# A change to a kernel

A Trainium2 kernel in raw Bass. Each change is traced through the code before it is run; then its result is given, and at the end why.

## The inputs

From the reference program:

~~~python
D_MODEL = 1024
BATCH = 1
SEQ = 256
DEPTH = 2
GRID_W = 64
CTX_LEN = 256
D_MIX = D_MODEL
CONF_W = D_MIX // 4
SCONV_W = D_MIX // 4
LRU_W = D_MIX // 2
MIX_HEAD_DIM = 64
MIX_HEADS = D_MIX // MIX_HEAD_DIM
CONF_K = 31
SCONV_K = 3
LRU_CONV_K = 4
CONF_PAD = ((CONF_K - 1) // 2, (CONF_K - 1) // 2)
SCONV_PAD = ((SCONV_K - 1) // 2, (SCONV_K - 1) // 2)
LRU_PAD = (LRU_CONV_K // 2, LRU_CONV_K - 1 - LRU_CONV_K // 2)
LRU_HEAD_DIM = 64
LRU_HEADS = LRU_W // LRU_HEAD_DIM
LRU_C = 8.0
D_FF = ((8 * D_MODEL // 3 + 127) // 128) * 128
N_EXPERTS = 8
TOP_K = 2
N_DENSE = (DEPTH + 1) // 2
N_MOE = DEPTH // 2
EPS = 1e-6
SPLITS = (CONF_W, 2 * CONF_W, 2 * CONF_W + SCONV_W, 2 * CONF_W + 2 * SCONV_W,
          2 * CONF_W + 3 * SCONV_W, 2 * CONF_W + 3 * SCONV_W + LRU_W)
W_IN_COLS = 2 * CONF_W + 3 * SCONV_W + 2 * LRU_W
C_X_START = SPLITS[4]
C_X_END = SPLITS[5]
kernel_name = 'hybrid_conformer_shortconv_rglru_moe_dit'
~~~

The reference program's inputs, by name, type and shape:

~~~text
x: float32 [1, 256, 1024]
c: float32 [1, 1024]
ctx: float32 [1, 256, 1024]
c_ctx: float32 [1024]
w_mod: float32 [2, 1024, 6144]
b_mod: float32 [2, 6144]
g_norm1: float32 [2, 1024]
g_norm2: float32 [2, 1024]
w_in: float32 [2, 1024, 2304]
conf_w: float32 [2, 31, 256]
conf_b: float32 [2, 256]
conf_ln_g: float32 [2, 256]
conf_ln_b: float32 [2, 256]
sconv_w: float32 [2, 3, 256]
lru_conv_w: float32 [2, 4, 512]
lru_conv_b: float32 [2, 512]
lru_wa: float32 [2, 2, 8, 64, 64]
lru_ba: float32 [2, 2, 512]
lru_wx: float32 [2, 2, 8, 64, 64]
lru_bx: float32 [2, 2, 512]
lru_lam: float32 [2, 2, 512]
g_mix: float32 [2, 1024]
w_out: float32 [2, 1024, 1024]
ffn_w1: float32 [1, 1024, 2816]
ffn_w3: float32 [1, 1024, 2816]
ffn_w2: float32 [1, 2816, 1024]
router_w: float32 [1, 1024, 8]
router_b: float32 [1, 8]
moe_w1: float32 [1, 8, 1024, 2816]
moe_w3: float32 [1, 8, 1024, 2816]
moe_w2: float32 [1, 8, 2816, 1024]
g_final: float32 [1024]
~~~

## The kernel

This version passes the check below. Parts that the changes do not touch are left out, as marked.

~~~python
import concourse.bass as bass
from concourse import mybir
from contextlib import ExitStack
F32 = mybir.dt.float32
F32R = mybir.dt.float32r
I32 = mybir.dt.int32
U32 = mybir.dt.uint32
ALU = mybir.AluOpType
ACT = mybir.ActivationFunctionType
AXX = mybir.AxisListType.X
P = 128
D = 1024
KD = D // P
NC = 256
NX = 256
# ... lines 16 to 18 left out
DFF = 2816
KF = DFF // P
KG = KF // 2
NE = 8
CAP = 128
MORE = 3
TURNS = NE + MORE + 1
# ... lines 26 to 29 left out
CW = 2048
RAW = 5
SPL = 3
WIN_ORDER = [0, 1, 4, 3, 2, 5, 6, 7, 8]
NWIN, NWOUT = 9, 4
UP, DOWN = 2 * KF // 2, KF // 2
PER_EXPERT = UP + DOWN
# ... lines 37 to 39 left out
E_SLOT = [s for n in (5, 5, 4, 5, 5, 4, 5) for s in range(n)]
assert len(E_SLOT) == PER_EXPERT and max(E_SLOT) < RAW
GATHER = UP + 4
UPC = [(m, 2 * q, 2, 1024 * g, 1024) for g in range(2) for m in range(2) for q in range(4)]
UPC += [c for m in range(2) for c in ((m, 0, 4, 2048, 512), (m, 4, 4, 2048, 512), (m, 0, 8, 2560, 256))]
assert len(UPC) == UP
PARTS = 6
W1_FIRST, W3_FIRST = (0, 8, 16), (4, 12, 19)
SILU_AT = {0: 3, 1: 3, 2: 11, 3: 11, 4: 18, 5: 19}
# ... lines 49 to 58 stand in the diff
    for name, rows in parts:
        COL[name] = row
        out.append((name, row, rows))
        row += rows
    return out, row
TABLES, COLS = [], 0
for _n, _parts in enumerate([
# ... lines 66 to 77 left out
class Count:
    def __init__(self, marks):
        self.n, self.marks, self.again = 0, marks, False
    def __call__(self, *name):
        self.n += 1
        if name and not self.again:
            assert name not in self.marks
            self.marks[name] = self.n
        return 1
SPLIT = [("w_in", 0, c) for c in WIN_ORDER] + [("w_out", 0, c) for c in range(NWOUT)]
# ... lines 88 to 100 left out
    chunks = [("x", 0), ("x", 1)] + [("mod", 0, j) for j in range(NORM1)] + SPLIT[:SPL]
# ... lines 102 to 106 left out
POS = {c: n for n, c in enumerate(CHUNKS)}
def width(c):
    return KG * P if c[0] == "down" else CW
def program(nc, a, out, known, marks):
    def at(*name):
        return known[name] if known else 1
    ctx = ExitStack()
    with ctx:
        def sem(name):
            return ctx.enter_context(nc.semaphore(name))
        cursor = [-(-nc.sbuf_base // 64) * 64]
        def sb(name, shape, dt=F32):
            size = 4
            for s in shape[1:]:
                size *= s
            t = nc.alloc_sbuf_tensor_at(name, shape, dt, offset=cursor[0])
            cursor[0] += -(-size // 32) * 32
            return t
        ident = sb("ident", [P, P])
# ... lines 126 to 138 left out
        raw = sb("raw", [P, RAW, CW])
        w_hi = sb("w_hi", [P, SPL, CW], F32R)
        w_lo = sb("w_lo", [P, SPL, CW], F32R)
        gates_at = cursor[0]
# ... lines 143 to 146 left out
        area = cursor[0]
# ... lines 148 to 158 left out
        cursor[0] = area
# ... lines 160 to 163 left out
        cursor[0] = rest
        rows_sb = sb("rows_sb", [P, 4, P])
        cursor[0] = rest
        f_hi = sb("f_hi", [P, KG, T], F32R)
        f_lo = sb("f_lo", [P, KG, T], F32R)
        cursor[0] = area
        hT = sb("hT", [P, KD, NX])
        ht_hi = sb("ht_hi", [P, 2, D], F32R)
        ht_lo = sb("ht_lo", [P, 2, D], F32R)
        sel = sb("sel", [P, 2, CAP], F32R)
        selT = sb("selT", [P, NX], F32R)
# ... lines 175 to 181 left out
        y_lo = sb("y_lo", [P, D], F32R)
# ... lines 183 to 186 left out
        top = sb("top", [P, 2, 8])
# ... lines 188 to 192 left out
        comb = sb("comb", [P, 2, TURNS])
        pos = sb("pos", [P, 2, TURNS])
        pos1 = sb("pos1", [P, 2, 1])
        cw1 = sb("cw1", [P, 2, 1])
        warm = sb("warm", [P, 1])
        slot_w = sb("slot_w", [P, 1])
        full = sb("full", [P, NE])
# ... lines 200 to 211 stand in the diff
        fo = sb("fo", [P, 2, D])
        bank = [ctx.enter_context(nc.psum_tensor(f"bank{i}", [P, 512], F32)) for i in range(8)]
        MOD, STAT = bank[6], bank[7]
        pe_done, act_done, dve_done, pool_done = sem("pe_done"), sem("act_done"), sem("dve_done"), sem("pool_done")
        table_in, gate_in, rout_in, stored = sem("table_in"), sem("gate_in"), sem("rout_in"), sem("stored")
# ... lines 217 to 222 stand in the diff
            arrived[c] = level[n % RAW]
        e_arrived, e_level = [], [0] * RAW
        for j in range(PER_EXPERT):
            e_level[E_SLOT[j]] += 16
            e_arrived.append(e_level[E_SLOT[j]])
# ... lines 228 to 249 left out
        def weights(c):
# ... lines 251 to 256 left out
                return a["w_out"][l].rearrange("(k p) c -> p k c", p=P)[:, :, 256 * c[2]:256 * c[2] + 256]
            if c[0] == "down":
                w = a["ffn_w2"][0].rearrange("(k p) c -> p k c", p=P)
                return w[:, KG * l:KG * l + KG, P * c[2]:P * c[2] + P]
# ... lines 261 to 266 stand in the diff
            if l == 0 and j < NORM1:
                return bank[j % 6][:, 0:256]
            return STAT[:, 0:256] if j % 2 else MOD[:, 256:512]
        def evacuated(c):
# ... lines 271 to 286 left out
        def _(sp):
            def load(c):
                n = POS[c]
                slot = raw[:, n % RAW, :]
                if n >= RAW:
                    sp.wait_ge(free_sem(CHUNKS[n - RAW]), at(*free_name(CHUNKS[n - RAW])))
                if c[0] == "up":
                    dst = slot.rearrange("p (k w c) -> p k w c", k=KD, w=2)
                    f = P * (KG * c[1] + c[2])
                    for w, name in enumerate(("ffn_w1", "ffn_w3")):
                        src = a[name][0].rearrange("(k p) c -> p k c", p=P)[:, :, f:f + P]
                        sp.dma_start(dst[:, :, w, :], src).then_inc(raw_in[n % RAW], 16)
                else:
                    k = {"x": 2, "down": KG}.get(c[0], KD)
                    dst = slot[:, 0:width(c)].rearrange("p (k c) -> p k c", k=k)
                    sp.dma_start(dst, weights(c)).then_inc(raw_in[n % RAW], 16)
            def gate_weights(l):
                for w, name in enumerate(("lru_wa", "lru_wx")):
                    for d in range(2):
                        src = a[name][l, d].rearrange("(t u) i j -> u i t j", u=2)
                        for u in range(2):
                            half = slice(64 * u, 64 * u + 64)
                            sp.dma_start(G[half, 8 * d + 4 * w:8 * d + 4 * w + 4, half], src[u])\
                              .then_inc(gate_in, 16)
            for n, (parts, _, _) in enumerate(TABLES):
                for name, row, rows in parts:
                    src = a[name]
# ... lines 314 to 321 left out
            for c in CHUNKS[2 + NORM1:]:
                if c == ("up", 0, 5):
                    sp.wait_ge(pe_done, at("gate", 0, 7))
                    gate_weights(1)
                load(c)
            def expert_chunk(e, j):
                slot = raw[:, E_SLOT[j], :]
                if j < UP:
                    m, k0, nk, c0, nc_ = UPC[j]
                    src = a[("moe_w1", "moe_w3")[m]][0].rearrange("e (k p) c -> (e k) p c", p=P)
                    src = src[bass.ds(e * KD + k0, nk), :, c0:c0 + nc_]
                    sp.dma_start(slot.rearrange("p (k c) -> p k c", k=nk), src.rearrange("k p c -> p k c"))\
                      .then_inc(exp_in[E_SLOT[j]], 16)
                else:
                    src = a["moe_w2"][0].rearrange("e (k p) c -> (e k) p c", p=P)
                    src = src[bass.ds(e * KF + 2 * (j - UP), 2), :, :]
                    sp.dma_start(slot.rearrange("p (k c) -> p k c", k=2), src.rearrange("k p c -> p k c"))\
# ... lines 339 to 345 stand in the diff
                elif before < SPL:
# ... lines 347 to 374 stand in the diff
                    chunks(after, 0, SPL, (NE + 1 + r) * K)
                sp.nop()
            sp.wait_ge(fin_dve, at("fin_out"))
            sp.dma_start(out[0].rearrange("(t p) c -> p t c", p=P), fo[:, :, :]).then_inc(stored, 16)
            sp.wait_ge(stored, 16)
        @block.gpsimd
        def _(pool):
            def own():
                if pool_n.n:
                    pool.wait_ge(pool_done, pool_n.n)
            for m, v in ((ident, 0.0), (ones_d, 1.0 / D), (eps, EPS)):
                own()
                nc.gpsimd.memset(m[:, :], v).then_inc(pool_done, pool_n())
            own()
            nc.gpsimd.affine_select(out=ident[:, :], in_=ident[:, :], compare_op=ALU.not_equal, fill=1.0, base=0,
                                    pattern=[[-1, P]], channel_multiplier=1).then_inc(pool_done, pool_n("ident"))
# ... lines 391 to 407 left out
            for l in range(2):
# ... lines 409 to 420 left out
                nc.gpsimd.affine_select(out=view, in_=view, compare_op=ALU.not_equal, fill=1.0, base=0,
                                        pattern=[[-2, KD], [-1, 2], [0, 64]], channel_multiplier=1)\
                    .then_inc(pool_done, pool_n("spread", l))
            pool.wait_ge(pe_done, at("mm", ORD[("w_out", 1, NWOUT - 1)]))
            own()
            nc.gpsimd.memset(one[:, :], 1.0).then_inc(pool_done, pool_n())
            own()
            nc.gpsimd.memset(all1[:, :], 1.0).then_inc(pool_done, pool_n())
            own()
            nc.gpsimd.memset(before[:, :], 1.0).then_inc(pool_done, pool_n())
            own()
            nc.gpsimd.iota(iota_s[:, :], pattern=[[1, CAP]], base=0, channel_multiplier=0,
                           allow_small_or_imprecise_dtypes=True).then_inc(pool_done, pool_n())
            own()
            nc.gpsimd.iota(iota_e[:, :], pattern=[[1, NE]], base=0, channel_multiplier=0,
                           allow_small_or_imprecise_dtypes=True).then_inc(pool_done, pool_n())
# ... lines 437 to 442 stand in the diff
        @block.tensor
        def _(pe):
            def mm(dst, lhsT, rhs, first, last):
                return nc.tensor.matmul(dst, lhsT, rhs, start=first, stop=last)
            def split_mm(dst, w, x, first, last):
                mm(dst, w[0], x[0], first, False)
                mm(dst, w[0], x[1], False, False)
                return mm(dst, w[1], x[0], False, last)
            pe.wait_ge(table_in, 16 * sum(len(parts) for parts, _, _ in TABLES))
            pe.wait_ge(pool_done, at("ident"))
            for n, (_, rows, _) in enumerate(TABLES):
                i = nc.tensor.transpose(STAT[:, P * n:P * n + rows], rows_sb[0:rows, n, :], ident[0:rows, 0:rows])
            i.then_inc(pe_done, pe_n("tables"))
# ... lines 456 to 607 left out
            for t in range(2):
# ... lines 609 to 611 left out
                i.then_inc(pe_done, pe_n("ht", t))
# ... lines 613 to 618 left out
            i.then_inc(pe_done, pe_n("rank"))
            Kd, Ka = at("per_expert", "dve"), at("per_expert", "act")
            def gather(name, part):
                src, b = ((ht_hi, 6), (ht_lo, 0))[part]
                for k in range(KD):
                    for t in range(2):
# ... lines 625 to 645 stand in the diff
                    i.then_inc(pe_done, pe_n("e_turn", p))
                def up(j):
                    m, k0, nk, c0, nc_ = UPC[j]
                    s = j % SPL
                    pe.wait_ge(dve_done, at("next_lo", j) - Kd + de if j < SPL else at("e_lo", j) + de)
                    for kk in range(nk):
                        for o in range(0, nc_, 512):
                            n = min(512, nc_ - o)
                            at_ = nc_ * kk + o
                            i = split_mm(bank[2 * m + (c0 + o) // 512 % 2][:, 0:n],
                                         (hc_hi[:, k0 + kk, :], hc_lo[:, k0 + kk, :]),
# ... lines 657 to 662 stand in the diff
                        pe.wait_ge(act_done, at("e_silu", 2 * W1_FIRST.index(j) - 1) + ae)
                    if j == W3_FIRST[0]:
# ... lines 665 to 675 stand in the diff
                            mm(bank[6][:, 256:257], sel[:, t, :].bitcast(F32), cw1[:, t, :], t == 0, t == 1)
# ... lines 677 to 686 stand in the diff
                    for kk in range(2):
                        k = 2 * (j - UP) + kk
                        for half in range(2):
                            cols = slice(D * kk + 512 * half, D * kk + 512 * half + 512)
                            i = split_mm(bank[4 + half][:, :], (hd_hi[:, k, :], hd_lo[:, k, :]),
                                         (w_hi[:, s, cols], w_lo[:, s, cols]), k == 0, k == KF - 1)
# ... lines 693 to 699 stand in the diff
                    if j == GATHER + 1:
                        gather("next_gather", 1)
# ... lines 702 to 715 stand in the diff
                with pe.If(left > 0):
                    expert(r + NE)
                pe.nop()
            pe.wait_ge(fin_dve, at("last_y"))
            for half in range(2):
                back(4 * half, fin_pe, fpe_n, "last_back")
# ... lines 722 to 732 left out
        def _(act):
# ... lines 734 to 886 left out
            for t in range(2):
                act.wait_ge(pe_done, at("ht", t))
                for half in range(2):
                    nc.scalar.activation(ht_hi[:, t, 512 * half:512 * half + 512], bank[2 * t + half][:, :], ACT.Copy)\
                        .then_inc(act_done, act_n("ht_hi", t, half))
            act.wait_ge(dve_done, at("gap"))
            nc.scalar.activation(pr[:, :, 1], pr[:, :, 0], ACT.Exp).then_inc(act_done, act_n("gap_exp"))
            Kp, Kd, Ka = (at("per_expert", x) for x in ("pe", "dve", "act"))
            def e_hi(j, shift, level, name):
                act.wait_ge(exp_in[E_SLOT[j]], e_arrived[j] + level)
                if name != "first_hi":
                    act.wait_ge(pe_done, at("e_mm", (j - SPL) % PER_EXPERT) + shift)
                nc.scalar.activation(w_hi[:, j % SPL, :], raw[:, E_SLOT[j], :], ACT.Copy)\
                    .then_inc(act_done, act_n(name, j))
            def gathered(shift, which, part, name):
                act.wait_ge(pe_done, at(which, part) + shift)
                dst, b = ((hc_hi, 6), (hc_lo, 0))[part]
                for half in range(2):
# ... lines 905 to 911 stand in the diff
                def hd_high(p):
                    n = part_cols(p) // P
                    act.wait_ge(pe_done, at("e_turn", p) + pp)
                    nc.scalar.activation(hd_hi[:, 4 * p:4 * p + n, :],
                                         bank[6 + p % 2][:, 0:n * P].rearrange("p (k c) -> p k c", c=CAP), ACT.Copy)\
                        .then_inc(act_done, act_n("e_hd_hi", p))
                for j in range(PER_EXPERT):
                    n = j + SPL
                    act.wait_ge(pe_done, at("e_mm", j) + pp)
                    if j == PER_EXPERT - 1:
                        act.wait_ge(dve_done, at("e_slot_w") + de)
                        for half in range(2):
                            nc.scalar.activation(y_hi[:, 512 * half:512 * half + 512], bank[4 + half][:, :], ACT.Copy,
                                                 scale=slot_w[:, :]).then_inc(act_done, act_n("e_y_hi", half))
                    if n < PER_EXPERT:
                        e_hi(n, pp, turn_no * e_level[E_SLOT[n]], "e_hi")
                    else:
                        n -= PER_EXPERT
                        e_hi(n, pp, (turn_no + 1) * e_level[E_SLOT[n]], "next_hi")
                    if j == SEL_AT:
                        act.wait_ge(pe_done, at("e_turned") + pp)
                        nc.scalar.activation(selT[:, :], bank[6][:, 0:NX], ACT.Copy)\
                            .then_inc(act_done, act_n("e_selT"))
                    for p in parts_at(TURN_AT, j - 1):
                        hd_high(p)
                    for p in parts_at(SILU_AT, j):
                        if p >= 2:
# ... lines 939 to 944 stand in the diff
                e_hi(j, 0, 0, "first_hi")
# ... lines 946 to 955 stand in the diff
                with act.If(left > 0):
                    expert(r + NE)
                act.nop()
            act.wait_ge(fin_pe, at("fin_ms"))
            nc.scalar.activation(rs[:, 0:NX], bank[5][:, 0:NX], ACT.Sqrt, bias=eps[:, :])\
# ... lines 961 to 966 left out
        def _(dve):
            V = nc.vector
            def own(back=0):
                dve.wait_ge(dve_done, dve_n.n - back)
# ... lines 971 to 1284 left out
            for t in range(2):
                V.scalar_tensor_tensor(comb[:, t, 0:NE], oh[:, 1, t, :], pr[:, t, 3:4], comb[:, t, 0:NE],
                                       ALU.mult, ALU.add).then_inc(dve_done, dve_n())
            dve.wait_ge(pe_done, at("rank"))
            V.scalar_tensor_tensor(pos[:, :, 0:NE], MOD[:, RANK:RANK + 2 * NE].rearrange("p (t e) -> p t e", t=2), 1.0,
                                   mask[:, :, :], ALU.add, ALU.mult).then_inc(dve_done, dve_n())
            own()
# ... lines 1292 to 1308 stand in the diff
                    dve.wait_ge(act_done, at("ht_hi", t, half))
# ... lines 1310 to 1317 stand in the diff
                for t in range(2):
                    V.tensor_scalar(sel[:, t, :], iota_s[:, :], pos1[:, t, :], None, ALU.is_equal)\
                        .then_inc(dve_done, dve_n(*((name,) if t else ())))
            def e_low(j, shift, high, name):
                dve.wait_ge(act_done, at(high, j) + shift)
                V.tensor_tensor(w_lo[:, j % SPL, :], raw[:, E_SLOT[j], :], w_hi[:, j % SPL, :].bitcast(F32),
                                ALU.subtract).then_inc(dve_done, dve_n(name, j))
            def add_back(d, done, level, count, name):
                dve.wait_ge(done, level)
                V.scalar_tensor_tensor(xT[:, d, NC:T],
# ... lines 1328 to 1334 stand in the diff
                    dve.wait_ge(act_done, at("e_hd_hi", p) + ae)
                    V.tensor_tensor(hd_lo[:, 4 * p:4 * p + n, :],
                                    bank[6 + p % 2][:, 0:n * P].rearrange("p (k c) -> p k c", c=CAP),
                                    hd_hi[:, 4 * p:4 * p + n, :].bitcast(F32), ALU.subtract)\
                        .then_inc(dve_done, dve_n("e_hd", p))
                for j in range(PER_EXPERT):
                    n = j + SPL
                    dve.wait_ge(pe_done, at("e_mm", j) + pp)
                    if j == PER_EXPERT - 1:
                        for half in range(2):
                            cols = slice(512 * half, 512 * half + 512)
                            dve.wait_ge(act_done, at("e_y_hi", half) + ae)
                            V.scalar_tensor_tensor(y_lo[:, cols], bank[4 + half][:, :], slot_w[:, :],
                                                   y_hi[:, cols].bitcast(F32), ALU.mult, ALU.subtract)\
                                .then_inc(dve_done, dve_n("e_y", half))
                    if 1 <= j <= KD // 2:
                        for d in (2 * j - 2, 2 * j - 1):
                            add_back(d, pe_done, at("e_back", d // 4) + pp,
                                     lambda *name: (dve_done, dve_n(*name)), "e_add")
                    if j == SEL_AT + 1:
                        dve.wait_ge(dve_done, at("e_end") - Kd + de)
                        dve.wait_ge(act_done, at("e_selT") + ae)
                        V.tensor_copy(slot_w[:, :], bank[6][:, 256:257]).then_inc(dve_done, dve_n("e_slot_w"))
                    for p in parts_at(HID_AT, j):
                        w = part_cols(p)
                        dve.wait_ge(act_done, at("e_silu", p) + ae)
                        if p >= 2:
# ... lines 1362 to 1367 stand in the diff
                        e_low(n, ae, "e_hi", "e_lo")
# ... lines 1369 to 1393 stand in the diff
                    expert(r + NE)
                dve.nop()
            V.memset(warm[:, :], 0.0).then_inc(fin_dve, fdve_n("last_y"))
            for d in range(KD):
# ... lines 1398 to 1402 left out
            V.reciprocal(rs[:, 0:NX], rs[:, 0:NX]).then_inc(fin_dve, fdve_n())
# ... lines 1404 to 1415 left out
def build(nc, shapes, known):
    aps = {n: nc.dram_tensor(f"in_{n}", shape, F32, kind="ExternalInput").ap() for n, shape in shapes.items()}
    out = nc.dram_tensor("out_0", (1, NX, D), F32, kind="ExternalOutput").ap()
    marks = {}
# ... lines 1420 to 1427 left out
    marks = build(bacc.Bacc("TRN2", target_bir_lowering=False, num_devices=1), shapes, None)
# ... lines 1429 to 1432 left out
~~~

## The check

Each version is built for the chip and then run in the instruction-level simulator with its race detector on. The run must end, and the outputs must be finite and agree with the reference within bounds. A version can fail by a data race, a semaphore race, a deadlock, NaN or inf, wrong values, a read of memory that it has not written, or a refusal by the build. The simulator fills memory that was never written with NaN and refuses most reads of bytes that still belong to an earlier tile.

## Change 1, to the kernel above

~~~diff
--- before.py
+++ after.py
@@ -49,10 +49,20 @@
 HID_AT = {0: 7, 1: 7, 2: 15, 3: 15, 4: 20, 5: 21}
 TURN_AT = {0: 8, 1: 9, 2: 16, 3: 17, 4: 22, 5: 23}
 SEL_AT, PICK_AT = 5, UP
+XCAP = 32
+XGROUP = P // XCAP
+X_SILU_AT = {0: 3, 1: 11, 2: 18}
+X_HID_AT = {0: 7, 1: 15, 2: 21}
+X_TURN_AT = {0: (12, 6), 1: (20, 6), 2: (24, 1)}
+Y_X = 2
 def part_cols(p):
     return 512 if p < PARTS - 1 else 256
 def parts_at(where, j):
-    return [p for p in range(PARTS) if where[p] == j]
+    return [p for p in where if where[p] == j]
+def x_place(kt):
+    if kt < 16:
+        return 2 * (kt // 8) + kt % 2, kt % 8 // 2
+    return (4, kt - 16) if kt < 20 else (5, kt - 20)
 COL = {}
 def table(parts):
     row, out = 0, []
@@ -200,12 +210,32 @@
         rev = sb("rev", [P, NE])
         again = sb("again", [P, 2, 8])
         again_i = sb("again_i", [P, 2, 8], I32)
+        key = sb("key", [P, NE])
+        skey = sb("skey", [P, NE])
+        thr = sb("thr", [P, NE])
+        cap = sb("cap", [P, NE])
+        order_u = sb("order_u", [P, NE], U32)
+        order_f = sb("order_f", [P, TURNS])
+        order_i = sb("order_i", [P, TURNS], I32)
+        col_i = sb("col_i", [P, TURNS], I32)
+        slot_wx = sb("slot_wx", [P, 1])
+        gm = sb("gm", [P, XGROUP])
+        selTx = sb("selTx", [P, XGROUP, NX])
         assert cursor[0] <= nc.sbuf_usable_end, cursor[0]
         cursor[0] = gates_at
         one = sb("one", [1, P])
         before = sb("before", [P, P])
         all1 = sb("all1", [P, P])
         iota_s = sb("iota_s", [P, CAP])
+        iota_x = sb("iota_x", [P, P])
+        sel_x = sb("sel_x", [P, 2, P], F32R)
+        hcx = sb("hcx", [P, KD, XCAP])
+        hidx = sb("hidx", [P, 256])
+        gsx = sb("gsx", [P, 256])
+        y_x = sb("y_x", [P, 256])
+        assert cursor[0] <= gates_at + 16 * P * 4, cursor[0]
+        cursor[0] = area
+        hdx = sb("hdx", [P, 6, P])
         cursor[0] = area
         fq = sb("fq", [P, KD, NX])
         fy = sb("fy", [P, KD, NX])
@@ -217,6 +247,7 @@
         raw_in = [sem(f"raw_in{s}") for s in range(RAW)]
         exp_in = [sem(f"exp_in{s}") for s in range(RAW)]
         fin_dve, fin_act, fin_pe = sem("fin_dve"), sem("fin_act"), sem("fin_pe")
+        x_dve, x_act, x_pe = sem("x_dve"), sem("x_act"), sem("x_pe")
         arrived, level = {}, [0] * RAW
         for n, c in enumerate(CHUNKS):
             level[n % RAW] += 32 if c[0] == "up" else 16
@@ -261,6 +292,7 @@
             return (a["ctx"] if l == 0 else a["x"])[0].rearrange("(t p) c -> p t c", p=P)
         pe_n, act_n, dve_n, pool_n = (Count(marks) for _ in range(4))
         fpe_n, fact_n, fdve_n = (Count(marks) for _ in range(3))
+        xpe_n, xact_n, xdve_n = (Count(marks) for _ in range(3))
         LOGIT, RANK = 256, 288
         BACK = (2, 3, 6, 7)
         def mod_rows(l, j):
@@ -339,7 +371,7 @@
                       .then_inc(exp_in[E_SLOT[j]], 16)
             K = at("per_expert", "dve")
             last = {E_SLOT[j]: j for j in range(PER_EXPERT)}
-            def slot_free(j, shift):
+            def slot_free(j, shift, top):
                 before = max([i for i in range(j) if E_SLOT[i] == E_SLOT[j]], default=None)
                 if before is None:
                     sp.wait_ge(dve_done, at("e_lo", last[E_SLOT[j]]) - K + shift)
@@ -347,28 +379,40 @@
                     sp.wait_ge(dve_done, at("next_lo", before) - K + shift)
                 else:
                     sp.wait_ge(dve_done, at("e_lo", before) + shift)
-            def chunks(e, j0, j1, shift):
+                if top:
+                    sp.wait_ge(x_pe, at("x_mm", last[E_SLOT[j]] if before is None else before))
+            def chunks(e, j0, j1, shift, top=False):
                 for j in range(j0, j1):
-                    slot_free(j, shift)
+                    slot_free(j, shift, top)
                     expert_chunk(e, j)
+            def expert_of(turn):
+                return sp.value_load(order_i[0:1, bass.ds(turn, 1)], min_val=0, max_val=NE - 1)
             for c in CHUNKS[-RAW:]:
                 sp.wait_ge(free_sem(c), at(*free_name(c)))
             sp.wait_ge(pe_done, at("mm", ORD[("w_out", 1, NWOUT - 1)]))
             sp.dma_start(rw[:, :, :], a["router_w"][0].rearrange("(k p) e -> p k e", p=P)).then_inc(rout_in, 16)
             sp.dma_start(rb[:, :], a["router_b"]).then_inc(rout_in, 16)
+            sp.wait_ge(dve_done, at("order"))
+            e = expert_of(0)
             for j in range(RAW):
-                expert_chunk(0, j)
+                expert_chunk(e, j)
             sp.wait_ge(dve_done, at("first_lo", SPL - 1))
-            with sp.Fori(0, NE - 1, 1) as e:
-                chunks(e, RAW, PER_EXPERT, e * K)
-                chunks(e + 1, 0, RAW, (e + 1) * K)
-            chunks(NE - 1, RAW, PER_EXPERT, (NE - 1) * K)
+            chunks(e, RAW, PER_EXPERT, 0, True)
+            e = expert_of(1)
+            chunks(e, 0, RAW, K, True)
+            with sp.Fori(1, NE - 1, 1) as turn:
+                e = expert_of(turn)
+                chunks(e, RAW, PER_EXPERT, turn * K)
+                e = expert_of(turn + 1)
+                chunks(e, 0, RAW, (turn + 1) * K)
+            e = expert_of(NE - 1)
+            chunks(e, RAW, PER_EXPERT, (NE - 1) * K)
             sp.wait_ge(dve_done, at("again"))
-            e = sp.value_load(again_i[0:1, 1, 0:1], min_val=0, max_val=NE - 1)
+            e = expert_of(NE)
             chunks(e, 0, SPL, NE * K)
             with sp.Fori(0, MORE, 1) as r:
-                e = sp.value_load(again_i[0:1, 1, bass.ds(r, 1)], min_val=0, max_val=NE - 1)
-                after = sp.value_load(again_i[0:1, 1, bass.ds(r + 1, 1)], min_val=0, max_val=NE - 1)
+                e = expert_of(NE + r)
+                after = expert_of(NE + 1 + r)
                 left = sp.value_load(again_i[0:1, 0, bass.ds(r, 1)], min_val=0, max_val=NE)
                 with sp.If(left > 0):
                     chunks(e, SPL, PER_EXPERT, (NE + r) * K)
@@ -437,6 +481,23 @@
             own()
             nc.gpsimd.affine_select(out=before[:, :], in_=before[:, :], compare_op=ALU.is_gt, fill=0.0, base=0,
                                     pattern=[[1, P]], channel_multiplier=-1).then_inc(pool_done, pool_n("routing"))
+            own()
+            nc.gpsimd.memset(thr[:, :], 8.0 * (CAP + 1) - 0.5).then_inc(pool_done, pool_n())
+            own()
+            nc.gpsimd.memset(cap[:, :], float(CAP)).then_inc(pool_done, pool_n())
+            own()
+            nc.gpsimd.memset(gm[:, :], 0.0).then_inc(pool_done, pool_n())
+            own()
+            nc.gpsimd.memset(thr[:, 0:1], 8.0 * (CAP + XCAP + 1) - 0.5).then_inc(pool_done, pool_n())
+            own()
+            nc.gpsimd.memset(cap[:, 0:1], float(CAP + XCAP)).then_inc(pool_done, pool_n())
+            for g in range(XGROUP):
+                own()
+                nc.gpsimd.memset(gm[XCAP * g:XCAP * g + XCAP, g:g + 1], 1.0).then_inc(pool_done, pool_n())
+                own()
+                nc.gpsimd.iota(iota_x[:, XCAP * g:XCAP * g + XCAP], pattern=[[1, XCAP]], base=CAP, channel_multiplier=0,
+                               allow_small_or_imprecise_dtypes=True)\
+                    .then_inc(pool_done, pool_n(*(("caps",) if g == XGROUP - 1 else ())))
             for nothing in (y_hi, y_lo, selT):
                 own()
                 nc.gpsimd.memset(nothing[:, :].bitcast(F32), 0.0).then_inc(pool_done, pool_n(*(("no_y",) if nothing is selT else ())))
@@ -625,21 +686,73 @@
                         i = mm(bank[b + k // 4][:, P * (k % 4):P * (k % 4) + P],
                                src[:, t, P * k:P * k + P], sel[:, t, :], t == 0, t == 1)
                 i.then_inc(pe_done, pe_n(name, part))
-            def back(d0, done, count, name):
+            def back(d0, done, count, name, top=False):
                 for d in range(d0, d0 + 4):
                     dst = bank[BACK[d // 2]][:, 256 * (d % 2):256 * (d % 2) + 256]
                     mm(dst, y_hi[:, P * d:P * d + P], selT[:, :], True, False)
-                    i = mm(dst, y_lo[:, P * d:P * d + P], selT[:, :], False, True)
+                    i = mm(dst, y_lo[:, P * d:P * d + P], selT[:, :], False, not top)
+                    if top:
+                        i = mm(dst, y_x[:, P * (d % 2):P * (d % 2) + P], selTx[:, d // 2, :], False, True)
                 i.then_inc(done, count(name, d0 // 4))
-            def expert(turn_no):
+            def x_mm(j):
+                slot = raw[:, E_SLOT[j], :]
+                pe.wait_ge(exp_in[E_SLOT[j]], e_arrived[j])
+                if j < UP:
+                    m, k0, nk, c0, nc_ = UPC[j]
+                    bw = 256 if nc_ == 1024 else P
+                    col = P if nc_ == 256 else 0
+                    if j in W1_FIRST[1:]:
+                        pe.wait_ge(x_act, at("x_silu", W1_FIRST.index(j) - 1))
+                    if j in W3_FIRST[1:]:
+                        pe.wait_ge(x_dve, at("x_hid", W3_FIRST.index(j) - 1))
+                    for kk in range(nk):
+                        for g in range(nc_ // bw):
+                            o = nc_ * kk + bw * g
+                            i = mm(bank[4 + m][XCAP * g:XCAP * g + XCAP, col:col + bw], hcx[:, k0 + kk, :],
+                                   slot[:, o:o + bw], k0 + kk == 0, k0 + kk == KD - 1)
+                else:
+                    for kk in range(2):
+                        k = 2 * (j - UP) + kk
+                        u, place = x_place(k)
+                        pe.wait_ge(x_act, at("x_hd", u // 2))
+                        for g in range(XGROUP):
+                            o = D * kk + 256 * g
+                            i = mm(bank[Y_X][XCAP * g:XCAP * g + XCAP, 0:256], hdx[:, u, XCAP * place:XCAP * place + XCAP],
+                                   slot[:, o:o + 256], k == 0, k == KF - 1)
+                i.then_inc(x_pe, xpe_n("x_mm", j))
+            def x_turn(n, b):
+                pe.wait_ge(x_dve, at("x_hid", n))
+                if b == 6:
+                    pe.wait_ge(dve_done, at("e_hd", 2 * n))
+                for t in range(2):
+                    i = nc.tensor.transpose(bank[b][:, P * t:P * t + P], hidx[:, P * t:P * t + P], ident[:, :])
+                i.then_inc(x_pe, xpe_n("x_turn", n))
+            def x_sel():
+                for t in range(2):
+                    mm(bank[7][:, 256:257], sel_x[:, t, :].bitcast(F32), cw1[:, t, :], t == 0, t == 1)
+                for t in range(2):
+                    i = nc.tensor.transpose(bank[7][:, P * t:P * t + P], sel_x[:, t, :].bitcast(F32), ident[:, :])
+                i.then_inc(x_pe, xpe_n("x_turned"))
+            def x_gather():
+                pe.wait_ge(x_dve, at("x_sel"))
+                for k in range(KD):
+                    for n, (src, t) in enumerate([(ht_hi, 0), (ht_hi, 1), (ht_lo, 0), (ht_lo, 1)]):
+                        i = mm(bank[Y_X][:, XCAP * k:XCAP * k + XCAP], src[:, t, P * k:P * k + P],
+                               sel_x[:, t, 0:XCAP], n == 0, n == 3)
+                i.then_inc(x_pe, xpe_n("x_gather"))
+            def expert(turn_no, top=False, top_back=False):
                 de, ae = turn_no * Kd, turn_no * Ka
                 def turn(p):
+                    if top and p in (2, 4):
+                        pe.wait_ge(x_act, at("x_hd", p // 2 - 1))
                     pe.wait_ge(dve_done, at("e_hid", p) + de)
                     if p >= 2:
                         pe.wait_ge(dve_done, at("e_hd", p - 2) + de)
                     else:
                         pe.wait_ge(act_done, at("e_selT") + ae)
                         pe.wait_ge(dve_done, at("e_slot_w") + de)
+                        if top:
+                            pe.wait_ge(x_dve, at("x_selT"))
                     for t in range(part_cols(p) // P):
                         i = nc.tensor.transpose(bank[6 + p % 2][:, P * t:P * t + P],
                                                 hid[:, p % 2, P * t:P * t + P], ident[:, :])
@@ -657,6 +770,10 @@
                                          (w_hi[:, s, at_:at_ + n], w_lo[:, s, at_:at_ + n]),
                                          k0 + kk == 0, k0 + kk == KD - 1)
                     i.then_inc(pe_done, pe_n("e_mm", j))
+                def x_turns(j):
+                    for n, (where, b) in X_TURN_AT.items():
+                        if top and j == where:
+                            x_turn(n, b)
                 pe.wait_ge(act_done, at("next_hc") - Ka + ae)
                 for j in range(UP):
                     if j in W1_FIRST[1:]:
@@ -665,11 +782,15 @@
                         pe.wait_ge(dve_done, at("e_add", 3) + de)
                     elif j in W3_FIRST:
                         pe.wait_ge(dve_done, at("e_hid", 2 * W3_FIRST.index(j) - 1) + de)
+                    if top:
+                        x_mm(j)
                     up(j)
                     if j == 0:
+                        if top_back:
+                            pe.wait_ge(x_act, at("x_y"))
                         for half in range(2):
                             pe.wait_ge(dve_done, at("e_y", half) - Kd + de)
-                            back(4 * half, pe_done, pe_n, "e_back")
+                            back(4 * half, pe_done, pe_n, "e_back", top_back)
                     if j == SEL_AT:
                         pe.wait_ge(dve_done, at("e_add", KD - 1) + de)
                         for t in range(2):
@@ -677,10 +798,17 @@
                         for t in range(2):
                             i = nc.tensor.transpose(bank[6][:, P * t:P * t + P], sel[:, t, :].bitcast(F32), ident[:, :])
                         i.then_inc(pe_done, pe_n("e_turned"))
+                        if top:
+                            x_sel()
                     for p in parts_at(TURN_AT, j):
                         turn(p)
+                    x_turns(j)
                 for j in range(UP, PER_EXPERT):
                     s = j % SPL
+                    if top and j == UP:
+                        pe.wait_ge(x_dve, at("x_hid", 2))
+                    if top:
+                        x_mm(j)
                     pe.wait_ge(dve_done, at("e_lo", j) + de)
                     if (j - UP) % 2 == 0:
                         pe.wait_ge(dve_done, at("e_hd", (j - UP) // 2) + de)
@@ -693,7 +821,10 @@
                     i.then_inc(pe_done, pe_n("e_mm", j))
                     for p in parts_at(TURN_AT, j):
                         turn(p)
+                    x_turns(j)
                     if j == GATHER:
+                        if top:
+                            pe.wait_ge(x_act, at("x_hd", 2))
                         pe.wait_ge(dve_done, at("next_sel") + de)
                         pe.wait_ge(dve_done, at("e_hd", PARTS - 1) + de)
                         gather("next_gather", 0)
@@ -702,14 +833,20 @@
             pe.wait_ge(dve_done, at("first_sel"))
             for part in range(2):
                 gather("first_gather", part)
+            x_gather()
             pe.wait_ge(act_done, at("first_hc"))
+            pe.wait_ge(x_dve, at("x_hc"))
             pe.wait_ge(dve_done, at("first_lo", SPL - 1))
             pe.wait_ge(pool_done, at("no_y"))
             n0 = pe_n.n
-            with pe.Fori(0, NE, 1) as e:
-                expert(e)
+            expert(0, top=True)
             marks[("per_expert", "pe")] = pe_n.n - n0
             pe_n.n, pe_n.again = n0, True
+            expert(1, top_back=True)
+            pe_n.n = n0
+            with pe.Fori(2, NE, 1) as e:
+                expert(e)
+            pe_n.n = n0
             pe.wait_ge(dve_done, at("again"))
             with pe.Fori(0, MORE, 1) as r:
                 left = pe.value_load(again_i[0:1, 0, bass.ds(r, 1)], min_val=0, max_val=NE)
@@ -905,7 +1042,24 @@
                     nc.scalar.activation(dst[:, 4 * half:4 * half + 4, :],
                                          bank[b + half][:, :].rearrange("p (k c) -> p k c", c=CAP), ACT.Copy)\
                         .then_inc(act_done, act_n(*((name,) if half and part else ())))
-            def expert(turn_no):
+            def x_step(j):
+                for n in parts_at(X_SILU_AT, j):
+                    if n:
+                        act.wait_ge(x_dve, at("x_hid", n - 1))
+                    act.wait_ge(x_pe, at("x_mm", j))
+                    nc.scalar.activation(gsx[:, :], bank[4][:, 0:256], ACT.Silu).then_inc(x_act, xact_n("x_silu", n))
+                for n, (where, b) in X_TURN_AT.items():
+                    if j == where + 1:
+                        act.wait_ge(x_pe, at("x_turn", n))
+                        nc.scalar.activation(hdx[:, 2 * n:2 * n + 2, :],
+                                             bank[b][:, 0:256].rearrange("p (u c) -> p u c", u=2), ACT.Copy)\
+                            .then_inc(x_act, xact_n("x_hd", n))
+                if j == PER_EXPERT - 1:
+                    act.wait_ge(x_dve, at("x_slot_w"))
+                    act.wait_ge(x_pe, at("x_mm", j))
+                    nc.scalar.activation(y_x[:, :], bank[Y_X][:, 0:256], ACT.Copy, scale=slot_wx[:, :])\
+                        .then_inc(x_act, xact_n("x_y"))
+            def expert(turn_no, top=False):
                 pp, de = turn_no * Kp, turn_no * Kd
                 act.wait_ge(act_done, at("table") - Ka + turn_no * Ka)
                 nc.scalar.activation(warm[:, :], eps[:, :], ACT.Silu).then_inc(act_done, act_n("table"))
@@ -939,6 +1093,8 @@
                             act.wait_ge(dve_done, at("e_hid", p - 2) + de)
                         nc.scalar.activation(gs[:, p % 2, 0:part_cols(p)], bank[p % 2][:, 0:part_cols(p)], ACT.Silu)\
                             .then_inc(act_done, act_n("e_silu", p))
+                    if top:
+                        x_step(j)
                     if j in (GATHER + 1, GATHER + 2):
                         gathered(pp, "next_gather", j - GATHER - 1, "next_hc")
             for j in range(SPL):
@@ -946,10 +1102,12 @@
             for part in range(2):
                 gathered(0, "first_gather", part, "first_hc")
             n0 = act_n.n
-            with act.Fori(0, NE, 1) as e:
-                expert(e)
+            expert(0, top=True)
             marks[("per_expert", "act")] = act_n.n - n0
             act_n.n, act_n.again = n0, True
+            with act.Fori(1, NE, 1) as e:
+                expert(e)
+            act_n.n = n0
             act.wait_ge(dve_done, at("again"))
             with act.Fori(0, MORE, 1) as r:
                 left = act.value_load(again_i[0:1, 0, bass.ds(r, 1)], min_val=0, max_val=NE)
@@ -1292,17 +1450,17 @@
             V.tensor_scalar(pos[:, :, 0:NE], pos[:, :, 0:NE], -1.0, None, ALU.add).then_inc(dve_done, dve_n())
             V.tensor_scalar(rev[:, :], iota_e[:, :], -1.0, float(NE), ALU.mult, ALU.add).then_inc(dve_done, dve_n())
             own()
-            V.scalar_tensor_tensor(full[:, :], MOD[:, RANK + 2 * NE:RANK + 3 * NE], float(CAP), rev[:, :],
-                                   ALU.is_gt, ALU.mult).then_inc(dve_done, dve_n())
-            own()
-            V.max(again[:, 0, :], full[:, :]).then_inc(dve_done, dve_n())
-            own()
-            V.tensor_scalar(again[:, 1, :], again[:, 0, :], -1.0, float(NE), ALU.mult, ALU.add)\
-                .then_inc(dve_done, dve_n())
-            own()
-            V.tensor_scalar(again[:, 1, :], again[:, 1, :], float(NE - 1), None, ALU.min).then_inc(dve_done, dve_n())
-            own()
-            V.tensor_copy(again_i[:, :, :], again[:, :, :]).then_inc(dve_done, dve_n("again"))
+            V.scalar_tensor_tensor(key[:, :], MOD[:, RANK + 2 * NE:RANK + 3 * NE], float(NE), rev[:, :],
+                                   ALU.mult, ALU.add).then_inc(dve_done, dve_n())
+            own()
+            V.max(skey[:, :], key[:, :]).then_inc(dve_done, dve_n())
+            own()
+            V.max_index(order_u[:, :], skey[:, :], key[:, :]).then_inc(dve_done, dve_n())
+            own()
+            V.tensor_copy(order_f[:, 0:NE], order_u[:, :]).then_inc(dve_done, dve_n())
+            own()
+            V.tensor_copy(order_i[:, 0:NE], order_f[:, 0:NE]).then_inc(dve_done, dve_n("order"))
+            V.tensor_copy(col_i[:, 0:NE], order_f[:, 0:NE]).then_inc(dve_done, dve_n())
             for t in range(2):
                 for half in range(2):
                     cols = slice(512 * half, 512 * half + 512)
@@ -1310,8 +1468,10 @@
                     V.tensor_tensor(ht_lo[:, t, cols], bank[2 * t + half][:, :], ht_hi[:, t, cols].bitcast(F32),
                                     ALU.subtract).then_inc(dve_done, dve_n())
             Kp, Ka, Kd = (at("per_expert", x) for x in ("pe", "act", "dve"))
-            def pick(column, name, shift):
+            def pick(turn, name, shift):
                 dve.wait_ge(dve_done, dve_n.n + shift)
+                c = dve.value_load(col_i[0:1, bass.ds(turn, 1)], min_val=0, max_val=TURNS - 1)
+                column = bass.ds(c, 1)
                 V.tensor_copy(pos1[:, :, :], pos[:, :, column]).then_inc(dve_done, dve_n())
                 V.tensor_copy(cw1[:, :, :], comb[:, :, column]).then_inc(dve_done, dve_n())
                 dve.wait_ge(dve_done, dve_n.n + shift)
@@ -1328,7 +1488,21 @@
                                        bank[BACK[d // 2]][:, 256 * (d % 2):256 * (d % 2) + 256],
                                        modT[:, 1, 40 + d, 1:2], xT[:, d, NC:T], ALU.mult, ALU.add)\
                     .then_inc(*count(name, d))
-            def expert(turn_no):
+            def x_step(j):
+                if j == SEL_AT + 1:
+                    dve.wait_ge(x_pe, at("x_turned"))
+                    V.tensor_copy(slot_wx[:, :], bank[7][:, 256:257]).then_inc(x_dve, xdve_n("x_slot_w"))
+                    for g in range(XGROUP):
+                        V.tensor_scalar(selTx[:, g, :], bank[7][:, 0:NX], gm[:, g:g + 1], None, ALU.mult)\
+                            .then_inc(x_dve, xdve_n(*(("x_selT",) if g == XGROUP - 1 else ())))
+                for n in parts_at(X_HID_AT, j):
+                    dve.wait_ge(x_act, at("x_silu", n))
+                    dve.wait_ge(x_pe, at("x_mm", j))
+                    if n:
+                        dve.wait_ge(x_pe, at("x_turn", n - 1))
+                    V.tensor_tensor(hidx[:, :], gsx[:, :], bank[5][:, 0:256], ALU.mult)\
+                        .then_inc(x_dve, xdve_n("x_hid", n))
+            def expert(turn_no, top=False):
                 pp, ae, de = turn_no * Kp, turn_no * Ka, turn_no * Kd
                 def hd_low(p):
                     n = part_cols(p) // P
@@ -1362,6 +1536,8 @@
                             dve.wait_ge(pe_done, at("e_turn", p - 2) + pp)
                         V.tensor_tensor(hid[:, p % 2, 0:w], gs[:, p % 2, 0:w], bank[2 + p % 2][:, 0:w],
                                         ALU.mult).then_inc(dve_done, dve_n("e_hid", p))
+                    if top:
+                        x_step(j)
                     for p in parts_at(TURN_AT, j - 2):
                         hd_low(p)
                     if n < PER_EXPERT:
@@ -1369,25 +1545,59 @@
                     else:
                         e_low(n - PER_EXPERT, ae, "next_hi", "next_lo")
                     if j == PICK_AT:
-                        pick(bass.ds(turn_no + 1, 1), "next_sel", de)
+                        pick(turn_no + 1, "next_sel", de)
                 dve.wait_ge(dve_done, dve_n.n + de)
                 V.memset(slot_w[:, :], 0.0).then_inc(dve_done, dve_n("e_end"))
-            pick(slice(0, 1), "first_sel", 0)
+            pick(0, "first_sel", 0)
+            dve.wait_ge(pool_done, at("caps"))
+            for t in range(2):
+                V.tensor_scalar(sel_x[:, t, :], iota_x[:, :], pos1[:, t, :], None, ALU.is_equal)\
+                    .then_inc(x_dve, xdve_n(*(("x_sel",) if t else ())))
+            V.tensor_tensor(key[:, :], skey[:, :], thr[:, :], ALU.subtract).then_inc(dve_done, dve_n())
+            own()
+            V.scalar_tensor_tensor(full[:, :], key[:, :], 0.0, rev[:, :], ALU.is_gt, ALU.mult)\
+                .then_inc(dve_done, dve_n())
+            own()
+            V.max(again[:, 0, :], full[:, :]).then_inc(dve_done, dve_n())
+            own()
+            V.tensor_scalar(again[:, 1, :], again[:, 0, :], -1.0, float(NE), ALU.mult, ALU.add)\
+                .then_inc(dve_done, dve_n())
+            own()
+            V.tensor_scalar(again[:, 1, :], again[:, 1, :], float(NE - 1), None, ALU.min).then_inc(dve_done, dve_n())
+            own()
+            V.tensor_copy(again_i[:, :, :], again[:, :, :]).then_inc(dve_done, dve_n())
+            own()
+            V.tensor_scalar(order_f[:, NE:TURNS], iota_s[:, NE:TURNS], 0.0, None, ALU.add).then_inc(dve_done, dve_n())
+            own()
+            V.tensor_copy(col_i[:, NE:TURNS], order_f[:, NE:TURNS]).then_inc(dve_done, dve_n())
             own()
             for r in range(MORE + 1):
-                e = dve.value_load(again_i[0:1, 1, r:r + 1], min_val=0, max_val=NE - 1)
-                V.tensor_scalar(pos[:, :, NE + r:NE + r + 1], pos[:, :, bass.ds(e, 1)], -float(CAP), None,
-                                ALU.add).then_inc(dve_done, dve_n())
+                at_r = dve.value_load(again_i[0:1, 1, r:r + 1], min_val=0, max_val=NE - 1)
+                V.tensor_copy(order_f[:, NE + r:NE + r + 1], order_f[:, bass.ds(at_r, 1)]).then_inc(dve_done, dve_n())
+                V.tensor_copy(full[:, r:r + 1], cap[:, bass.ds(at_r, 1)]).then_inc(dve_done, dve_n())
+            own()
+            V.tensor_copy(order_i[:, NE:TURNS], order_f[:, NE:TURNS]).then_inc(dve_done, dve_n("again"))
+            own()
+            for r in range(MORE + 1):
+                e = dve.value_load(order_i[0:1, NE + r:NE + r + 1], min_val=0, max_val=NE - 1)
+                for t in range(2):
+                    V.tensor_tensor(pos[:, t, NE + r:NE + r + 1], pos[:, t, bass.ds(e, 1)], full[:, r:r + 1],
+                                    ALU.subtract).then_inc(dve_done, dve_n())
                 V.tensor_copy(comb[:, :, NE + r:NE + r + 1], comb[:, :, bass.ds(e, 1)]).then_inc(dve_done, dve_n())
             for j in range(SPL):
                 e_low(j, 0, "first_hi", "first_lo")
+            dve.wait_ge(x_pe, at("x_gather"))
+            V.tensor_copy(hcx[:, :, :], bank[Y_X][:, 0:KD * XCAP].rearrange("p (k c) -> p k c", c=XCAP))\
+                .then_inc(x_dve, xdve_n("x_hc"))
             n0 = dve_n.n
-            with dve.Fori(0, NE, 1) as e:
-                expert(e)
+            expert(0, top=True)
             K = dve_n.n - n0
             marks[("per_expert", "dve")] = K
+            dve_n.n, dve_n.again = n0, True
+            with dve.Fori(1, NE, 1) as e:
+                expert(e)
             dve.wait_ge(dve_done, n0 + NE * K)
-            dve_n.n, dve_n.again = n0, True
+            dve_n.n = n0
             with dve.Fori(0, MORE, 1) as r:
                 left = dve.value_load(again_i[0:1, 0, bass.ds(r, 1)], min_val=0, max_val=NE)
                 with dve.If(left > 0):
~~~

### Trace

1. Hunks in order.
- Constants: XCAP=32, XGROUP=4, X_SILU_AT, X_HID_AT, X_TURN_AT, Y_X=2 and x_place; parts_at now walks its dict.
- SBUF: key, skey, thr, cap, order_*, col_i, slot_wx, gm, selTx; over the gate area iota_x, sel_x, hcx, hidx, gsx, y_x; over `area`, hdx.
- Semaphores x_dve, x_act, x_pe and their counters.
- SP: experts are taken from order_i; top slots also wait for x_mm.
- Pool: thr, cap, gm, iota_x.
- PE: x_mm, x_turn, x_sel, x_gather, a top `back`; expert 0 and expert 1 are peeled.
- ACT: x_step, with expert 0 peeled.
- DVE: sorting, pick through col_i, extra-turn tables, x_step, with expert 0 peeled.

2. Space. The gate overlay is one, before, all1, iota_s and iota_x at 512 each, then sel_x, hcx, hidx, gsx and y_x at 1024 each: 2560+5120=7680, under 8192. hdx takes 3072 bytes, inside hT's 8192. The other additions are 128 for key..cap, 32+64+64+64 for the order tables, 64 for slot_wx and gm, and 4096 for selTx, about 4.5 KiB. The base total cannot be formed, because the lines are left out.

3. Sorting. key = 8*count + rev with rev = 8-e, so keys are unique. V.max gives skey descending and max_index gives the experts. Each dependent step has own(). SP waits `at("order")` before reading order_i[0]. In its Fori, turns 1..6 read indices up to 7, all written by that copy.

4. Threshold: is 8*(CAP+1)-0.5 exact? Count 129 gives at least 1033 > 1031.5. Count 128 with e=0 gives 1032, also flagged. That only adds a turn with no rows. Four flagged would need sums such as 3*129+128=515 > 512, or all four at 128, of which only e=0 exceeds 1031.5. MORE=3 holds. At position 0, 1287.5 means count above 160, with the same harmless edge.

5. Extra turns. again[:,1] holds sorted positions. order_f[8..11] first gets iota_s 8..11, is copied to col_i after own(), and is then overwritten after own() by the real expert ids. `full[:, r]` takes cap[at_r], 160 or 128, on all partitions, since cap was memset over all of them. pos[:, t, 8+r] = pos[e]-full. pick(turn) with turn up to 11 reads col_i[11]=11, in bounds. The DVE waits for "caps" before thr and cap are read, and gm and iota_x are covered by the same mark.

6. x gather. pick(0) ends with pos1 written and waited for. sel_x compares with 128..159 repeated four times. PE waits x_sel and accumulates 8 groups of 32 columns in bank 2, each complete before the next start. Was bank 2 still read by ht_lo? pick begins with a wait on every dve_done increment, so those reads ended. hcx is copied under x_gather, and PE waits x_hc before expert 0.

7. Up matmuls, outputs bank[4+m][32g:32g+32]. Chunks 0..3 give bank 4 columns 0:256, 4..7 bank 5, 8..11 bank 4, 12..15 bank 5. Chunks 16,17 use bw=128, col 0; chunk 18 uses g=0,1 with col 128. Does the start of chunk 18 spoil chunks 16,17? The Trainium skill's PSUM page says the first matmul clears bits over the bank and written quadrants, not data. The earlier group is complete, so its sums stay. Quadrants 2,3 at columns 128:256 keep finite data from the previous round. x_place(20),(21) give (5,0),(5,1), so those columns are never used. The four quadrants' groups are independent by the same page, and every matmul has K=128, so no different row tiles meet.

8. Reuse of banks 4 and 5. x_mm(8) waits x_silu 0, x_mm(16) x_silu 1, x_mm(12) x_hid 0, x_mm(19) x_hid 1. The main down product starts in bank 4 at j=22, where PE waits x_hid 2; the DVE issues that after x_silu 2 and x_mm(21). No reader overlaps a writer.

9. Bank 6. x_turn 0 at j=12 waits e_hd 0; ACT reads it at step 13; turn(2) at 16 waits x_hd 0. x_turn 1 at j=20 waits e_hd 2, and turn(4) at 22 waits x_hd 1. Bank 7: x_sel at j=5 follows the e_add KD-1 wait; DVE reads at step 6; turn(0) waits x_selT, ahead of turn(1). Bank 1: x_turn 2 at j=24 waits x_hid 2, which the DVE issues behind e_hid 5, itself behind the wait on e_silu 5. The gather into bank 1 comes after the x_hd 2 wait at j=26.

10. Bank 2 for the x down product at j=22: is e_hid 4, which reads bank 2 at DVE step 20, finished? The PE wait is on x_hid 2, a later DVE instruction on another semaphore. The Trainium skill's VectorE page says the next op does not start until the pipe empties, and the skill's PSUM page says the queue is strict FIFO, so the read of e_hid 4 has ended. The ACT read for y_x waits x_mm(32). Bank 2 is next written by back in expert 1, after the x_y wait.

11. Layout of the product. hidx transposed gives hdx[:, 2n+t, 32g+c]. kt=9 gives u=3, place 0: group 1, t=1, g=0, and column block 9 is indeed 1024+128. kt=18 gives u=4, place 2. x_mm(26) has k=8, u=2, waiting x_hd 1; x_mm(30) has k=16, waiting x_hd 2. y_x[32g+c, 0:256] is output block g; back uses y_x columns 128*(d%2) with selTx[:, d//2], whose mask gm leaves only rows 32g..32g+31. slot_wx is the weight per repeated slot. The values agree.

12. Buffer reuse in x. gsx: silu n waits x_hid n-1. hidx: hid n waits x_turn n-1. cw1 is rewritten by pick at j=22, after e_mm 22, long after x_sel. hdx overlies hT, whose readers ended before the experts.

13. Slots. SP's top wait adds x_mm(before). Chunk 14 (slot 0) waits x_mm(10); ACT needs chunk 14 at step 11, after e_mm 11. Chunk 28 (slot 0) waits x_mm(24); ACT needs it at step 25. The next expert's chunk 0 waits x_mm(28), needed at step 30; chunk 4 waits x_mm(32), which depends on none of them. PE waits exp_in at the exact level of chunk j, and that slot cannot be reloaded until x_mm(j) has incremented, so no later increment mixes in.

14. Cycles. DVE step 15 waits x_turn 0 (PE 12); ACT 21 waits x_turn 1 (PE 20); DVE step 21 waits x_mm(21) and x_turn 1; PE 22 waits x_hid 2. PE 26 waits x_hd 2 from ACT 25, which needs e_mm 25. All point backward.

15. Counters. x operations count on x_* only, so the per-expert K of PE, ACT and DVE is unchanged. pe_n.n is reset before expert 1, before Fori(2,NE) and after it. The DVE's n is n0 before Fori(1,NE) and again before the extra turns, so dve_n.n+de is right at e=1 and e=7. With top=False in those loops, no x name repeats.

16. Operand rules. Pool memsets of gm start at 0,32,64,96 in SBUF. The x_hid multiply has one PSUM input. PSUM writes are fp32. fp32 and F32R products share one group in back, each instruction with matching operands.

17. No fault is found. The riskiest new access is the x down product in bank 2 and bank 4's handover at j=22, closed by `pe.wait_ge(x_dve, at("x_hid", 2))`. The residual risk is the unseen SBUF total and builder rules for 32-row outputs. The forecast is a pass.

Verdict before the run: it passes the check (chance of passing: 80 in 100).

### Result

The version passed the check.

## Why change 1 passed

A near version failed with a data race:

~~~text
RaceCondition: Serialization hazard (Pool instruction with Q7 core 2 writing SBUF partitions 32-47 then Pool instruction with Q7 core 0 writing SBUF partitions 32-47): the earlier instruction is Pool instruction #40 and engine Pool is only synchronized with Pool instructions through #36 when the current instruction issues; two Q7 cores both reading, or both writing, the same 16 SBUF partitions at the same time can corrupt data and hang the Pool engine (seen on trn2 hardware). Make the Pool engine wait for the earlier instruction's completion before it issues the current one.
Earlier instruction:
[cut]
~~~

From that version to this one:

~~~diff
--- before.py
+++ after.py
@@ -484,11 +484,16 @@
             own()
             nc.gpsimd.memset(thr[:, :], 8.0 * (CAP + 1) - 0.5).then_inc(pool_done, pool_n())
+            own()
             nc.gpsimd.memset(cap[:, :], float(CAP)).then_inc(pool_done, pool_n())
+            own()
             nc.gpsimd.memset(gm[:, :], 0.0).then_inc(pool_done, pool_n())
             own()
             nc.gpsimd.memset(thr[:, 0:1], 8.0 * (CAP + XCAP + 1) - 0.5).then_inc(pool_done, pool_n())
+            own()
             nc.gpsimd.memset(cap[:, 0:1], float(CAP + XCAP)).then_inc(pool_done, pool_n())
             for g in range(XGROUP):
+                own()
                 nc.gpsimd.memset(gm[XCAP * g:XCAP * g + XCAP, g:g + 1], 1.0).then_inc(pool_done, pool_n())
+                own()
                 nc.gpsimd.iota(iota_x[:, XCAP * g:XCAP * g + XCAP], pattern=[[1, XCAP]], base=CAP, channel_multiplier=0,
                                allow_small_or_imprecise_dtypes=True)\
@@ -730,4 +735,5 @@
                 i.then_inc(x_pe, xpe_n("x_turned"))
             def x_gather():
+                pe.wait_ge(x_dve, at("x_sel"))
                 for k in range(KD):
                     for n, (src, t) in enumerate([(ht_hi, 0), (ht_hi, 1), (ht_lo, 0), (ht_lo, 1)]):
~~~

The most fragile place is the new Pool block. A Pool compute instruction counts its Q7 cores from the operand's start partition. `gm[XCAP * g:XCAP * g + XCAP, g:g + 1]` at g=1 starts at partition 32, so core 0 writes 32-47. A full-height operand such as `iota_x` has core 2 on those partitions. The tiles differ, so bytes do not conflict; the cores do.

In the near version, the last `own()` before the loop stood ahead of `memset(thr[:, 0:1]`, so it waited through the full `gm` memset. Then came `thr`, `cap`, `gm` at g=0, `iota_x` at g=0, and `gm` at g=1. If the `gm` memset is #36, the g=0 iota is #40, which fits the message: "only synchronized with Pool instructions through #36". The message does not name the operands, so the pair is likely the g=0 iota and the g=1 memset.

Here `own()` precedes both loop instructions, and its `pool.wait_ge(pool_done, pool_n.n)` waits for every earlier Pool increment. The diff also adds `pe.wait_ge(x_dve, at("x_sel"))` at the head of `x_gather`. That line orders the PE's reads of `sel_x` after the DVE's writes; it is a separate repair, and the message says nothing of it. The deciding rule, that two Q7 cores must not both read or both write the same 16 partitions at the same time, comes from the message. The GPSIMD page supports only that consecutive Pool instructions are no barrier between cores and that a completion wait is needed. The hazard is real on trn2; this version was not run on a chip.

The trace in hindsight. The bank and slot tracing in steps 7 to 14 carried the pass. The Pool risk was missed: step 16 says "Pool memsets of gm start at 0,32,64,96 in SBUF" and tests only legality; no step cites `own()` in that block.

Step 10 quotes the VectorE page without its warning that an op not held starts earlier, so `e_hid` 4's finished bank 2 read rests on DVE order; the simulator accepted it, the chip was not run.

Step 2's base total and step 12's claim that `hT`'s readers had ended rest on left-out lines. The result settles the SBUF fit and the build's acceptance of 32-row outputs.

To carry over. When a change adds Pool instructions whose operands start at different partitions, map each one's cores from its own start and check for a completion wait wherever different cores both write, or both read, the same 16 partitions, even in unrelated tiles.
